# A change to a kernel

A Trainium2 kernel in Tile. Each change is traced through the code before it is run; then its result is given, and at the end why.

## The inputs

From the reference program:

~~~python
D_MODEL = 2048
BATCH = 1
SEQ = 512
DEPTH = 1
MIX_WIDTH = D_MODEL
ATTN_HEADS = 8
HEAD_DIM = 128
ATTN_WIDTH = ATTN_HEADS * HEAD_DIM
LRU_HEADS = 8
LRU_WIDTH = MIX_WIDTH - ATTN_WIDTH
LRU_BLOCK = LRU_WIDTH // LRU_HEADS
CONV_WIDTH = 4
LRU_C = 8.0
D_FF = 4 * D_MODEL
Q_BLOCK = 128
N_MOD = 6
IN_COLS = 3 * ATTN_WIDTH + 2 * LRU_WIDTH
EPS = 1e-6
kernel_name = "hymba_stickbreak_rglru_sqrelu_adaln"
_drawn_inputs = setup_inputs
def setup_inputs(seed: int = 0) -> dict:
    key = jax.random.key(seed)
    ks = jax.random.split(key, 24)
    f32 = jnp.float32
    nrm = lambda k, shape, s: jax.random.normal(k, shape, f32) * s
    u = jax.random.uniform(ks[11], (DEPTH, LRU_WIDTH), f32, 0.9, 0.999)
    a_base = u ** (1.0 / LRU_C)
    lru_lambda = jnp.log(a_base) - jnp.log1p(-a_base)
    return {
        "x": nrm(ks[0], (BATCH, SEQ, D_MODEL), 1.0),
        "c": nrm(ks[1], (BATCH, D_MODEL), 1.0),
        "w_ada": nrm(ks[2], (DEPTH, D_MODEL, N_MOD * D_MODEL), 0.5 * D_MODEL ** -0.5),
        "b_ada": nrm(ks[3], (DEPTH, N_MOD * D_MODEL), 0.02),
        "g_norm_mix": 1.0 + nrm(ks[4], (DEPTH, D_MODEL), 0.02),
        "w_in": nrm(ks[5], (DEPTH, D_MODEL, IN_COLS), D_MODEL ** -0.5),
        "w_conv": nrm(ks[6], (DEPTH, CONV_WIDTH, LRU_WIDTH), CONV_WIDTH ** -0.5),
        "b_conv": nrm(ks[7], (DEPTH, LRU_WIDTH), 0.02),
        "w_rg_a": nrm(ks[8], (DEPTH, LRU_HEADS, LRU_BLOCK, LRU_BLOCK), LRU_BLOCK ** -0.5),
        "b_rg_a": nrm(ks[9], (DEPTH, LRU_WIDTH), 0.02),
        "w_rg_x": nrm(ks[10], (DEPTH, LRU_HEADS, LRU_BLOCK, LRU_BLOCK), LRU_BLOCK ** -0.5),
        "b_rg_x": nrm(ks[12], (DEPTH, LRU_WIDTH), 0.02),
        "lru_lambda": lru_lambda,
        "g_attn_out": 1.0 + nrm(ks[13], (DEPTH, ATTN_WIDTH), 0.02),
        "g_lru_out": 1.0 + nrm(ks[14], (DEPTH, LRU_WIDTH), 0.02),
        "w_out": nrm(ks[15], (DEPTH, MIX_WIDTH, D_MODEL), MIX_WIDTH ** -0.5),
        "g_norm_mlp": 1.0 + nrm(ks[16], (DEPTH, D_MODEL), 0.02),
        "w_mlp_in": nrm(ks[17], (DEPTH, D_MODEL, D_FF), D_MODEL ** -0.5),
        "w_mlp_out": nrm(ks[18], (DEPTH, D_FF, D_MODEL), D_FF ** -0.5),
        "g_norm_final": 1.0 + nrm(ks[19], (D_MODEL,), 0.02),
    }
def setup_inputs(seed=0):
    import zlib
    import numpy as np
    out = dict(_drawn_inputs(seed))
    spreads = {}
    factors = {'g_norm_mix': 8.0,
     'b_conv': 4.353,
     'b_rg_a': 37.388,
     'b_rg_x': 30.725,
     'g_attn_out': 105.027,
     'g_lru_out': 111.875,
     'g_norm_mlp': 17.925,
     'g_norm_final': 24.5}
    for name, (base, spread) in spreads.items():
        noise = np.random.default_rng([zlib.crc32(name.encode()), seed]).standard_normal(out[name].shape)
        drawn = base * np.exp(spread * noise) if base else spread * noise
        out[name] = __import__('jax').numpy.asarray(drawn.astype(out[name].dtype))
    for name, factor in factors.items():
        out[name] = (out[name] * factor).astype(out[name].dtype)
    return out
~~~

## The kernel

This version passes the check below. Parts that the changes do not touch are left out, as marked.

~~~python
import itertools
import math
from contextlib import ExitStack
import concourse.bass as bass
import concourse.tile as tile
from concourse import bass_isa
from concourse import mybir
from concourse._compat import with_exitstack
F32 = mybir.dt.float32
F32R = mybir.dt.float32r
AF = mybir.ActivationFunctionType
ALU = mybir.AluOpType
PSUM = bass.MemoryType.PSUM
P = 128
S = 512
D = 2048
NK = D // P
HEADS = 8
AW = 1024
DFF = 8192
EPS = 1e-6
QSCALE = 128.0 ** -0.5
C_BADA = 0
C_GMIX = 96
C_GMLP = 112
C_GFIN = 128
C_GATT = 144
C_GLRU = 152
C_CONV = 160
C_BCONV = 192
C_BRA = 200
C_BRX = 208
C_LAM = 216
NPK = 224
SH1, SC1, GT1, SH2, SC2, GT2 = range(6)
URGENT = 150
EVAC = 88
PAD, SHIFT = 8, 16
BUFS = {"cb": 2, "a": 64, "ga": 2, "n": 5}
COLS = {
    "wr": 512, "wh": 512, "wl": 512, "x": 1024, "cb": 1024, "tt": 1280, "n": 512, "a": 512, "ga": 4,
    "raw": 1024, "ts": 1024, "w3": 768, "w4": 1024, "w5": 1024, "shift": SHIFT,
}
STAGES = {
    "front": ("left", {"wr": 4, "wh": 3, "wl": 3}),
    "rows": ("right", {"x": 4, "tt": 4}),
    "sums": ("right", {"ts": 2, "raw": 3, "w4": 4}),
    "mlp": ("left", {"shift": 1, "w5": 1, "w3": 6}),
}
BANKS = ["mm"] * 4 + ["z"] * 3 + ["o"]
BANKS2 = ["o"] + ["z"] * 3 + ["mm"] * 4
PBUFS = {"mm": 4, "z": 3, "o": 1}
@with_exitstack
def hybrid_layer_kernel(
    ctx: ExitStack,
    tc: tile.TileContext,
    xT: bass.AP,
    c: bass.AP,
    w_adaT: bass.AP,
    pk: bass.AP,
    w_in: bass.AP,
    w_rg: bass.AP,
    w_out: bass.AP,
    w_mlp_in: bass.AP,
    w_mlp_out: bass.AP,
    outT: bass.AP,
):
    nc = tc.nc
    sp = ctx.enter_context(tc.tile_pool(name="sp", bufs=1))
    region = {}
    pools, split_tag = {}, itertools.cycle(["w4"] * 4 + ["w5"])
    def stage(name):
        side, tags = STAGES[name]
        for tag in [t for t, (_, _, s) in pools.items() if s == side]:
            del pools[tag]
        region[side].close()
        pool = region[side].enter_context(tc.tile_pool(name=name, bufs=1, reuse_waits="tile", side=side))
        for tag, bufs in tags.items():
            pools[tag] = pool, bufs, side
            new(tag)
    pp = ctx.enter_context(tc.tile_pool(name="pp", bufs=1, space=PSUM))
    dp = ctx.enter_context(tc.tile_pool(name="dp", bufs=1, space=bass.MemoryType.DRAM))
    count = [0]
    def T(tag, dt=F32, cols=None):
        return new(next(split_tag) if tag == "w4" else tag, dt, cols)
    def new(tag, dt=F32, cols=None):
        count[0] += 1
        pool, bufs = (sp, BUFS[tag]) if tag in BUFS else pools[tag][:2]
        return pool.tile([P, cols or COLS[tag]], dt, tag=tag, name=f"{tag}_{count[0]}", bufs=bufs)
    def bank(tag):
        count[0] += 1
        return pp.tile([P, S], F32, tag=tag, name=f"ps_{tag}_{count[0]}", bufs=PBUFS[tag])
    def const(cols, name, dt=F32):
        return sp.tile([P, cols], dt, tag=name, name=name)
    act = nc.scalar.activation
    stt = nc.vector.scalar_tensor_tensor
    tt = nc.vector.tensor_tensor
    mm = nc.tensor.matmul
    def f32(ap):
        return ap.bitcast(F32)
    def low(out, full, high):
        tt(out=out, in0=full, in1=f32(high), op=ALU.subtract)
    def split(full, tag):
        h = T(tag, F32R)
        act(h, full, AF.Copy)
        lo = T(tag, F32R)
        low(lo, full, h)
        return h, lo
    vec = const(NPK, "vec")
    ones, ntri, nones_r = const(P, "ones"), const(P, "ntri", F32R), const(P, "nones_r", F32R)
    top = ctx.enter_context(tc.tile_pool(name="top", bufs=1, side="right"))
    cmask, eps, gm2 = const(P, "cmask"), const(1, "eps"), const(NK, "gm2")
    nspl, spe, shb = const(HEADS, "nspl"), const(HEADS, "spe"), const(2 * HEADS, "shb")
    mods, gm1, spl = (top.tile([P, n], F32, tag=t, name=t) for n, t in ((96, "mods"), (NK, "gm1"), (HEADS, "spl")))
    region |= {side: ctx.enter_context(ExitStack()) for side in ("right", "left")}
    new("ga")
    const(PAD, "pad")
    cb = [T("cb"), T("cb")]
    for tag in ("n", "a"):
        new(tag)
    stage("rows")
    stage("front")
    nc.scalar.dma_start(vec, pk)
    def col(base, j):
        return vec[:, base + j : base + j + 1]
    def triangles():
        nones = T("n", cols=P)
        nc.gpsimd.memset(nones, -1.0)
        ntri_f = T("n", cols=P)
        nc.gpsimd.affine_select(
            out=ntri_f, in_=nones, pattern=[[-1, P]], compare_op=ALU.is_ge, fill=0.0, base=0, channel_multiplier=1
        )
        nc.gpsimd.memset(cmask, 0.0)
        nc.gpsimd.affine_select(
            out=cmask, in_=cmask, pattern=[[1, P]], compare_op=ALU.is_gt, fill=-1e30, base=0, channel_multiplier=-1
        )
        act(ntri, ntri_f, AF.Copy)
        act(nones_r, nones, AF.Copy)
    nc.vector.memset(ones, 1.0)
    nc.vector.memset(eps, EPS)
    crow = T("tt")
    nc.sync.dma_start(crow[0:1, :1024], c[:, 1024:])
    nc.sync.dma_start(cb[0], c[:, :1024].broadcast_to([P, 1024]))
    act(cb[0], cb[0], AF.Silu)
    for i in range(2):
        v = slice(i * S, (i + 1) * S)
        ps = bank("mm")
        mm(ps, ones[0:1, :], crow[0:1, v], start=True, stop=True)
        act(cb[1][:, v], ps, AF.Silu)
    def later(ins):
        return tc.keep_in_program_order(ins)
    def mod(m, j):
        return mods[:, m * NK + j : m * NK + j + 1]
    class Rows:
        def __init__(self, *ms):
            self.todo = [(m * NK + j, q) for m in ms for j in range(NK) for q in range(2)]
            self.tiles = {}
        def load(self, n, tags):
            queue = nc.sync if tags is MID else nc.sync if tags is LATE else nc.sync
            for _ in range(n):
                if self.todo and tags:
                    i, q = self.todo.pop(0)
                    t = T(next(tags))[:, :1024]
                    later(queue.dma_start(t, w_adaT[i * P : (i + 1) * P, q * 1024 : (q + 1) * 1024]))
                    self.tiles[i, q] = t
        def row(self, m, j, tags, q=None):
            i = m * NK + j
            if q in (None, 0):
                self.ga = T("ga")
            for q_ in (0, 1) if q is None else (q,):
                if (i, q_) not in self.tiles:
                    self.load(2, tags)
                t = self.tiles.pop((i, q_))
                ins = stt(
                    out=t, in0=t, scalar=1.0, in1=cb[q_], op0=ALU.mult, op1=ALU.mult, accum_out=self.ga[:, q_ : q_ + 1],
                )
                if q is not None:
                    later(ins)
                del t
                if tags is not MID:
                    self.load(1, tags)
            if q != 0:
                stt(
                    out=mod(m, j), in0=self.ga[:, 0:1], scalar=self.ga[:, 1:2], in1=col(C_BADA, i), op0=ALU.add, op1=ALU.add,
                )
    rows, rows2 = Rows(SC1, SH1), Rows(GT1, SC2, SH2)
    MID = itertools.cycle(["x"])
    LATE = itertools.cycle(["x", "tt"])
    tags2 = [MID]
    def weights(src, tag=None, urgent=URGENT, pin=False):
        n = src.shape[-1] if len(src.shape) == 2 else src.shape[1] * src.shape[2]
        with tc.high_priority(offset=urgent):
            r = T("wr" if tag not in ("w3", "w4", "ts") else "raw")
            dst = r[:, :n] if len(src.shape) == 2 else r[:, :n].rearrange("p (a b) -> p a b", b=src.shape[2])
            dma = nc.sync.dma_start(dst, src)
            if pin:
                later(dma)
            if tag in ("w4", "ts"):
                both = T(tag, F32R)
                h, lo = both[:, :S], both[:, S : 2 * S]
            else:
                h, lo = T(tag or "wh", F32R), T(tag or "wl", F32R)
            act(h[:, :n], r[:, :n], AF.Copy)
            low(lo[:, :n], r[:, :n], h[:, :n])
        return h, lo
    class Half:
        def __init__(self, ap, tok):
            self.ap, self.tok = ap, tok
        def __getitem__(self, at):
            assert at[1] == self.tok
            return self.ap
    def mm3(out, wh, wl, ah, al, start, stop, pin=False, **kw):
        first = mm(out, wh, ah, start=start, stop=False, **kw)
        if pin:
            later(first)
        mm(out, wh, al, start=False, stop=False, **kw)
        mm(out, wl, ah, start=False, stop=stop, **kw)
    def blk(o):
        return slice(o * P, (o + 1) * P)
    class Lane:
        def __init__(self):
            self.queue, self.wait = [], 0.0
        def add(self, *gens):
            self.queue += gens
        def next(self):
            if not self.queue:
                return False
            try:
                self.wait += next(self.queue[0]) or 0.0
            except StopIteration:
                self.queue.pop(0)
            return True
        def run(self, dt):
            self.wait -= dt
            while self.wait <= 1e-6 and self.next():
                pass
            if not self.queue:
                self.wait = max(self.wait, 0.0)
        def drain(self):
            while self.next():
                pass
            self.wait = 0.0
    bg, bgl, bg2 = Lane(), Lane(), Lane()
    def tick(dt=1.0):
        for lane in (bg, bgl, bg2):
            lane.run(dt)
    def ending(load, step, ks, done, dt=0.5):
        w = [load(k) for k in ks]
        for o in range(4):
            for k, w_ in zip(ks, w):
                step(k, w_, [o])
            done(o)
            tick(dt)
    def group(banks, ks, src, operand, done, begun=(0, None)):
        def step(k, w, os=range(4)):
            for o in os:
                mm3(banks[o], w[0][:, blk(o)], w[1][:, blk(o)], *operand(k), k == ks[0], k == ks[-1])
        for i, k in enumerate(ks[:-2]):
            if i == begun[0] and begun[1]:
                begun[1]()
            step(k, weights(src(k)))
            tick()
        ending(lambda k: weights(src(k)), step, ks[-2:], done)
    def rnorm(*args):
        return list(rnorm_steps(*args))[1]
    def rnorm_steps(accs, n, ptag, tok=slice(0, S), r=None):
        m = T("n")[:, tok]
# ... lines 268 to 276 left out
        r = r_[:, tok]
        ins = act(r, ps, AF.Ln, bias=eps[:, 0:1], scale=1.0 / n)
        if ptag is None:
            later(ins)
        ins = nc.vector.tensor_scalar(out=m, in0=ps, scalar1=1.0 / n, scalar2=EPS, op0=ALU.mult, op1=ALU.add)
        if ptag is None:
            later(ins)
        act(r, r, AF.Exp, scale=-0.5)
        tt(out=m, in0=m, in1=r, op=ALU.mult)
# ... lines 286 to 288 left out
    def add_square(acc, src, tmp, first):
        if first:
            act(acc, src, AF.Square)
        else:
            act(tmp, src, AF.Square)
            tt(out=acc, in0=acc, in1=tmp, op=ALU.add)
    XR, XG = 3 * AW, 4 * AW
    acc = T("n")
    xs, xhl, hT = {}, {}, {}
    def load_x(k):
        xs[k] = T("a")
        with tc.high_priority(offset=XPRI):
            ins = nc.sync.dma_start(xs[k], xT[blk(k), :])
            if k == 0:
                later(ins)
        add_square(acc, xs[k], T("n"), k == 0)
    def prep1(k, tags):
        rows.row(SC1, k, tags)
        g = gm1[:, k : k + 1]
        stt(out=g, in0=mod(SC1, k), scalar=1.0, in1=col(C_GMIX, k), op0=ALU.add, op1=ALU.mult)
        h, lo = T("a", F32R), T("a", F32R)
        act(h, xs[k], AF.Copy, scale=g)
        stt(out=lo, in0=xs[k], scalar=g, in1=f32(h), op0=ALU.mult, op1=ALU.subtract)
        xhl[k] = h, lo
    def prep2(k):
        rows.row(SH1, k, EARLY)
        t = xs[k]
        stt(out=t, in0=t, scalar=gm1[:, k : k + 1], in1=r1, op0=ALU.mult, op1=ALU.mult)
        h, lo = T("a", F32R), T("a", F32R)
        act(h, t, AF.Identity, bias=mod(SH1, k))
        stt(out=lo, in0=t, scalar=mod(SH1, k), in1=f32(h), op0=ALU.add, op1=ALU.subtract)
        hT[k] = (h, lo)
    def copy(i, out, src):
        if i % 2:
            act(out, src, AF.Copy)
        else:
            nc.vector.tensor_copy(out, src)
    AHEAD, XPRI = 3, 42
    def weights1(k, halves=(0, 1)):
        return [weights(w_in[blk(k), XR + i * 512 : XR + (i + 1) * 512], tag="a", urgent=min(k * 28, URGENT), pin=True) for i in halves]
    RPRI = 250
    EARLY = itertools.cycle(["x", "tt"] * 3 + ["x"])
# ... lines 331 to 338 left out
    for k in range(NK):
        if k + 1 < NK:
# ... lines 341 to 344 left out
            if k + 3 == NK - 1:
                with tc.high_priority(offset=RPRI):
                    r1_gen = rnorm_steps([acc], D, None)
                    next(r1_gen)
            if k + 1 == NK - 1:
                with tc.high_priority(offset=RPRI):
                    r1 = next(r1_gen)
            prep1(k + 1, EARLY)
# ... lines 353 to 363 left out
    for o in range(8):
        t = T("a")
        act(t, banks[o], AF.Copy)
        xr_t.append(t)
    triangles()
    qk, vt, o_t = {}, {}, []
    src_qk = w_in[:, : 2 * AW].rearrange("k (a b) -> k a b", a=2)
    def src_v(k, h0, n):
        return w_in[blk(k), 2 * AW + h0 * P : 2 * AW + (h0 + n) * P]
    def qk_evac(bs, h0, os=range(4)):
        for b in os:
            h, lo = T("a", F32R), T("a", F32R)
            s = QSCALE if b < 2 else 1.0
            with tc.high_priority(offset=EVAC):
                act(h, bs[b], AF.Copy, scale=s)
                stt(out=lo, in0=bs[b], scalar=s, in1=f32(h), op0=ALU.mult, op1=ALU.subtract)
            qk[(b // 2, h0 + b % 2)] = (h, lo)
    def v_mm(bs, w, k, os=range(4)):
        (ah, al), (wh, wl) = hT[k], w
        for b in os:
            mm(bs[b], ah[:, blk(b)], wh, start=k == 0, stop=False)
            mm(bs[b], al[:, blk(b)], wh, start=False, stop=False)
            mm(bs[b], ah[:, blk(b)], wl, start=False, stop=k == NK - 1)
    v_tiles = {}
    def v_evac(bs, h0, os=range(4)):
        for b in os:
            c = slice(b % 2 * 256, b % 2 * 256 + 256)
            for p in range(2):
# ... lines 392 to 394 left out
                src = bs[b][:, p * 256 : p * 256 + 256]
                with tc.high_priority(offset=EVAC):
                    act(h[:, c], src, AF.Copy)
                    tt(out=lo[:, c], in0=src, in1=f32(h[:, c]), op=ALU.subtract)
                for hd in range(2):
# ... lines 400 to 411 left out
    def qk_group(h0, begun=(0, None)):
        bs = [bank("mm") for _ in range(4)]
        group(bs, range(NK), lambda k: src_qk[blk(k), :, h0 * P : (h0 + 2) * P], lambda k: hT[k], lambda o: qk_evac(bs, h0, [o]), begun)
    def v_group(h0):
        bs = [bank("mm") for _ in range(4)]
        load, step = lambda k: weights(src_v(k, h0, 4)), lambda k, w, os: v_mm(bs, w, k, os)
        for k in range(NK - 2):
            step(k, load(k), range(4))
            tick()
        ending(load, step, range(NK - 2, NK), lambda o: v_evac(bs, h0, [o]))
# ... lines 422 to 424 left out
    def lru_shift():
        e = spe
        lam = vec[:, C_LAM : C_LAM + HEADS]
        tc.keep_in_program_order(act(e, lam, AF.Abs))
        act(e, e, AF.Exp, scale=-1.0)
        act(e, e, AF.Ln, bias=1.0)
# ... lines 431 to 445 left out
        for o in range(HEADS):
            ins = mm(ps[:, 2 * o : 2 * o + 2], accb[:, blk(o)], ones[:, 0:2], start=True, stop=True)
            if o == 0:
                later(ins)
        nc.vector.tensor_copy(shb, ps[:, : 2 * HEADS])
        yield 1.0
# ... lines 452 to 465 left out
    def gates(o):
        y, t = conv_y[o], xr_t[o]
        hl = T("x", F32R)
        act(hl[:, :S], y, AF.Copy)
        low(hl[:, S:], y, hl[:, :S])
        wh, wl = weights(w_rg[blk(o), :])
# ... lines 472 to 500 left out
    def lru_out(o0):
        for o in range(o0, o0 + 4):
            act(xg_t[o], xg_t[o], AF.Gelu_apprx_tanh)
        yield 1.0
        for o in range(o0, o0 + 4):
            g = xg_t[o]
            tt(out=g, in0=conv_y[o], in1=g, op=ALU.mult)
            add_square(acc_l, g, T("n"), o == 0)
            yield 1.0
    acc_a = T("n")
    AT = {0: (0, 0), 1: (1, 0), 3: (1, 384), 2: (2, 0)}
    TB = [(0, 512), (512, 512), (1024, 256)]
    def cols(j, t0):
        b, off = AT[j]
        return slice(off + t0 - P * j, off + S - P * j)
    def tcols(j, t0):
        b, off = AT[j]
        return slice(TB[b][0] + off + t0 - P * j, TB[b][0] + off + S - P * j)
    def scores(hd):
        (qh, ql), (kh, kl) = qk[(0, hd)], qk[(1, hd)]
        zb = [bank("z") for _ in range(3)]
        for j in (0, 1, 3, 2):
            out = zb[AT[j][0]][:, cols(j, P * j)]
            mm3(
                out, kh[:, blk(j)], kl[:, blk(j)], qh[:, P * j :], ql[:, P * j :], j != 3, False, pin=j == 0,
                skip_group_check=True,
            )
# ... lines 528 to 536 left out
        nh, nl = T("tt", F32R), T("tt", F32R)
        with tc.high_priority(offset=EVAC):
            act(nh, e, AF.Copy)
            low(nl, e, nh)
        return zb, nh, nl
    def shares(zb, nh, nl):
        pin = True
        for part in (nh, nl):
            for j, i in ((j, i) for j in (0, 1, 3, 2) for i in range(j, 4)):
                st = ntri if i == j else nones_r
                ins = mm(
                    zb[AT[j][0]][:, cols(j, P * i)], st, part[:, tcols(i, P * i)], start=False,
                    stop=i == 3 and part is nl, skip_group_check=True,
                )
                if pin:
                    later(ins)
                pin = False
        w = T("tt")
        for b, (o, n) in enumerate(TB):
            act(w[:, o : o + n], zb[b][:, :n], AF.Exp)
        wh, wl = T("tt", F32R), T("tt", F32R)
        act(wh, w, AF.Copy)
        low(wl, w, wh)
        return w, wh, wl
    def values(hd, w, wh, wl):
        ob = bank("o")
        for j in range(4):
            vh, vl = vt[(hd, j)]
            c = tcols(j, P * j)
            mm3(ob[:, P * j :], vh, vl, wh[:, c], wl[:, c], j == 0, j == 3, pin=j == 0)
        o = T("a")
        act(o, ob, AF.Copy)
        add_square(acc_a, o, w[:, :S], hd == 0)
        o_t.append(o)
# ... lines 571 to 585 left out
    def adas(m):
        for j in range(NK):
            if tags2[0] is MID:
                rows2.row(m, j, MID)
                yield pace[0]
            else:
                for q in range(2):
                    rows2.row(m, j, LATE, q)
                    yield pace[0] / 2
        ready.add(m)
    pace = [3.2]
    def ensure(m):
        while m not in ready:
            assert bg2.next()
    mixed = {}
    def mix(k, src, gcol, r):
        stt(out=src, in0=src, scalar=gcol, in1=r, op0=ALU.mult, op1=ALU.mult)
        mixed[k] = split(src, "a")
    def attn_mix():
        r_a = rnorm([acc_a], AW, None)
        yield 2.0
        for o in range(HEADS):
            mix(o, o_t[o], col(C_GATT, o), r_a)
            yield 1.6
    def lru_mix():
        r_l = rnorm([acc_l], AW, None)
        yield 0.93
        for o in range(HEADS):
            mix(HEADS + o, xg_t[o], col(C_GLRU, o), r_l)
            yield 0.42
    def xg_group(o0, tags):
        bs = [bank(t) for t in tags]
        def evac(b):
            t = T("a")
            copy(b, t, bs[b])
            xg_t[o0 + b] = t
        group(bs, range(NK), lambda k: w_in[blk(k), XG + o0 * P : XG + (o0 + 4) * P], lambda k: hT[k], evac)
    bgl.add(lru_shift(), *[conv(o) for o in range(4)])
    bg.add(pair(0))
    qk_group(2)
    bg.drain()
    bg.add(pair(2))
    bg2.add(adas(GT1), adas(SC2), adas(SH2))
    v_group(4)
    bg.drain()
    pace[0] = 1.6
    def recurrence():
        pace[0] = 3.2
        bgl.add(*[gates(o) for o in range(4)], scans(range(4)), *[conv(o) for o in range(4, 8)])
    qk_group(4, (8, recurrence))
    bg.add(pair(4))
    qk_group(6, (8, lambda: bgl.add(*[gates(o) for o in range(4, 8)], scans(range(4, 8)))))
    bg.drain()
    bg.add(pair(6))
    xg_group(0, BANKS[:4])
    bg.drain()
    bgl.drain()
    bg.add(attn_mix())
    bgl.add(lru_out(0))
    tags2[0] = LATE
    rows2.load(5, LATE)
    xg_group(4, BANKS[4:])
    bg.drain()
    bgl.add(lru_out(4))
    bgl.add(lru_mix())
    x1 = {}
    acc1 = T("n")
    ALL = slice(0, S)
    def product(bs, src, operand, ks, tok, first=None, last=None, held=None, keep=None, each=None, part=None, urgent=URGENT):
        first = ks[0] if first is None else first
        last = ks[-1] if last is None else last
        w = {}
        def chunk(bs, k, os=range(4)):
            (wh, wl), (ah, al) = w[k], operand(k)
            for o in os:
                mm3(
                    bs[o][:, tok], wh[:, blk(o)], wl[:, blk(o)], ah[:, tok], al[:, tok], k == first, k == last,
                    skip_group_check=True,
                )
        for k in ks:
            if held is not None and k in held:
                wh, wl = held[k]
            else:
                wh, wl = weights(src(k), keep and keep.get(k), urgent)
                if keep and k in keep:
                    held[k] = (wh, wl)
            w[k] = wh, wl
            if each is None:
                chunk(bs, k)
                tick()
        if each is not None:
            for o in range(len(bs)):
                for i, k in enumerate(ks):
                    part(o, i)
                    chunk(bs, k, [o])
                    tick(0.25)
                each(o)
    def out_src(g):
        return lambda k: w_out[blk(k), g * 512 : (g + 1) * 512]
    def out_evac(outs, g, tok, held=None):
        for o in range(4):
            k = g * 4 + o
            if k not in x1:
                x1[k] = T("a")
            if held:
                xr_ = held[o // 2][:, o % 2 * S : (o % 2 + 1) * S]
            else:
                xr_ = T("n")
                nc.sync.dma_start(xr_[:, tok], xT[blk(k), tok])
            t = x1[k][:, tok]
            stt(out=t, in0=outs[o], scalar=mod(GT1, k), in1=xr_[:, tok], op0=ALU.mult, op1=ALU.add)
            add_square(acc1[:, tok], t, xr_[:, tok], k == 0)
    A_, L_ = list(range(HEADS)), list(range(HEADS, NK))
    mx = lambda k: mixed[k]
    b0, b1 = [bank(t) for t in BANKS[:4]], [bank(t) for t in BANKS[4:]]
    pace[0] = 2.2
    product(b0, out_src(0), mx, A_, ALL, 0, NK - 1)
    product(b1, out_src(1), mx, A_, ALL, 0, NK - 1)
    bgl.drain()
    pace[0] = 2.2
    product(b0, out_src(0), mx, L_, ALL, 0, NK - 1)
    ensure(GT1)
    out_evac(b0, 0, ALL)
    product(b1, out_src(1), mx, L_, ALL, 0, NK - 1)
    out_evac(b1, 1, ALL)
    b0 = [bank(t) for t in BANKS[:4]]
    product(b0, out_src(2), mx, A_, ALL, last=NK - 1)
    ensure(SC2)
    ensure(SH2)
    stage("sums")
    product(b0, out_src(2), mx, L_, ALL, first=0)
    out_evac(b0, 2, ALL)
    stage("mlp")
    stt(
        out=gm2, in0=mods[:, SC2 * NK : (SC2 + 1) * NK], scalar=1.0, in1=vec[:, C_GMLP : C_GMLP + NK],
        op0=ALU.add, op1=ALU.mult,
    )
    KP = NK // 2
    NG = DFF // 512
    HT = 256
    A, B = slice(0, HT), slice(HT, S)
    q_ = lambda i: slice(i * HT, (i + 1) * HT)
    raw_h, raw_l, fin, fin2, half2, other, sums_ = {}, {}, {}, {}, {}, {}, {}
    partD = [dp.tile([P, 6 * S], F32, name=f"part_{g}") for g in range(NG)]
    sumD = [dp.tile([P, 4 * S], F32, name=f"sum_{g}") for g in range(NG)]
    LAST = NG - 4, NG - 3
    p21D = [dp.tile([P, 2 * S], F32, name=f"p21_{g}") if g in LAST else None for g in range(NG)]
    x1D = [dp.tile([P, S], F32, name=f"x1_{k}") for k in range(NK)]
    x2D = [dp.tile([P, S], F32, name=f"x2_{k}") for k in range(4)]
    def prep_a(r2):
        for k in PAIRED:
            j, c = k % KP, k // KP
            if c == 0:
                fin[j], raw_h[j], raw_l[j] = T("a"), T("a", F32R), T("a", F32R)
            t = T("n")[:, :HT]
            stt(out=t, in0=x1[k][:, A], scalar=gm2[:, k : k + 1], in1=r2[:, A], op0=ALU.mult, op1=ALU.mult)
            h = raw_h[j][:, q_(c)]
            act(h, t, AF.Identity, bias=mod(SH2, k))
            act(fin[j][:, q_(c)], t, AF.Identity, bias=mod(SH2, k))
            stt(out=raw_l[j][:, q_(c)], in0=t, scalar=mod(SH2, k), in1=f32(h), op0=ALU.add, op1=ALU.subtract)
            yield 0.7
    def prep_b(r2):
        for k in BACK:
            j, c = k % KP, k // KP
            if c == 0:
                fin2[j] = T("a")
            t = T("n")[:, :HT]
            stt(out=t, in0=x1[k][:, B], scalar=gm2[:, k : k + 1], in1=r2[:, B], op0=ALU.mult, op1=ALU.mult)
            hl = T("a", F32R)
            act(hl[:, q_(0)], t, AF.Identity, bias=mod(SH2, k))
            act(fin2[j][:, q_(c)], t, AF.Identity, bias=mod(SH2, k))
            stt(out=hl[:, q_(1)], in0=t, scalar=mod(SH2, k), in1=f32(hl[:, q_(0)]), op0=ALU.add, op1=ALU.subtract)
            (half2 if c else other)[j] = hl
            yield 0.8
    def sums():
        for j in range(KP)[::-1]:
            f1, f2 = fin[j], fin2[j]
            s12, s34 = T("n"), T("n")
            tt(out=s12[:, q_(0)], in0=f2[:, q_(0)], in1=f2[:, q_(1)], op=ALU.subtract)
            tt(out=s34[:, q_(0)], in0=f1[:, q_(0)], in1=f2[:, q_(0)], op=ALU.subtract)
            tt(out=s12[:, q_(1)], in0=s12[:, q_(0)], in1=f1[:, q_(0)], op=ALU.subtract)
            tt(out=s34[:, q_(1)], in0=f1[:, q_(1)], in1=s12[:, q_(1)], op=ALU.add)
            sums_[j] = [split(t, "a") for t in (s12, s34)]
            yield 3.0 if j > 4 else 1.0
    def norm3(tok, prep, ptag):
        yield 5.0
        rnorm([acc1], D, ptag, tok, r2)
        yield 0.5
        yield from prep(r2)
    def in_src(f0):
        return lambda k: w_mlp_in[blk(k), f0 : f0 + 512]
    def keep_parts(g, r11, r12, r22, r21, dt=1.0):
        for n, r in enumerate((r11, r12, r22, r21)):
            if g:
                act(r, r, AF.Relu)
            act(r, r, AF.Square)
            if n < 3 or p21D[g]:
                for i, t in enumerate(split(r, "a")):
                    dst = (
                        partD[g].rearrange("p (b f i t) -> p b f i t", b=2, f=3, i=2)[:, :, n, i, :] if n < 3
                        else p21D[g].rearrange("p (b i t) -> p b i t", b=2, i=2)[:, :, i, :]
                    )
                    nc.gpsimd.dma_start(dst, f32(t).rearrange("p (b t) -> p b t", b=2))
            yield dt
        dst = sumD[g].rearrange("p (b n t) -> p b n t", b=2, n=4)
        s1, s2 = T("a"), T("a")
        for n, (out, i0, i1, op) in enumerate((
            (s1, r21, r22, ALU.subtract), (s2, s1, r11, ALU.subtract), (r11, r11, r21, ALU.subtract),
            (r12, r12, s2, ALU.add),
        )):
            tt(out=out, in0=i0, in1=i1, op=op)
            nc.gpsimd.dma_start(dst[:, :, n, :], out.rearrange("p (b t) -> p b t", b=2))
            yield dt
    def hold_parts(g, r11, r12, r22, r21):
        out = {}
        for n, r in (("11", r11), ("12", r12), ("22", r22), ("21", r21)):
            act(r, r, AF.Relu)
            act(r, r, AF.Square)
            if n != "21":
                out[n] = split(r, "a")
            yield 0.8
        s1, s2 = T("a"), T("a")
        for n, o, i0, i1, op in (
            ("s1", s1, r21, r22, ALU.subtract), ("s2", s2, s1, r11, ALU.subtract), ("s3", r11, r11, r21, ALU.subtract),
            ("s4", r12, r12, s2, ALU.add),
        ):
            tt(out=o, in0=i0, in1=i1, op=op)
            if n == "s1":
                out[n] = split(s1, "a")
                yield 0.8
            elif n == "s4":
                for n, o in (("s2", s2), ("s3", r11), ("s4", r12)):
                    out[n] = split(o, "a")
                    yield 0.8
        for b in range(2):
            pairs[2 * g + b] = {n: tuple(t[:, q_(b)] for t in ts) for n, ts in out.items()}
    def relu_half(bs):
        rs = T("a"), T("a")
        for r, b in zip(rs, bs):
            act(r, b, AF.Relu)
        return rs
    PAIRED = [k for j in range(KP) for k in (j, j + KP)]
    BACK = [k for j in range(KP)[::-1] for k in (j, j + KP)]
    def halves(bs):
        return [b[:, q_(i)] for b in bs for i in range(2)]
    def half_product(bs, src, operand, ks, held, keep={}):
        for k in ks:
            wh, wl = held[k] if k in held else weights(src(k), keep.get(k, "w4"))
            if k in keep:
                held[k] = wh, wl
            ah, al = operand(k)
            for o, out in enumerate(halves(bs)):
                mm3(
                    out, wh[:, blk(o)], wl[:, blk(o)], ah, al, k == ks[0] and o % 2 == 0, k == ks[-1],
                    skip_group_check=True,
                )
            tick()
    def mixed_half(tok):
        return lambda k: [t[:, tok] for t in mixed[k]]
    def h2_half(tok):
        def of(k):
            j, c = k % KP, k // KP
            if tok.start == 0:
                return raw_h[j][:, q_(c)], raw_l[j][:, q_(c)]
            side = half2 if c else other
            while j not in side:
                assert bg.next()
            return side[j][:, q_(0)], side[j][:, q_(1)]
        return of
    r2 = T("n")
    order = A_ + L_
    x3 = [T("ts") for _ in range(2)]
    for i, t in enumerate(x3):
        nc.sync.dma_start(
            t.rearrange("p (b t) -> p b t", b=2),
            xT[(12 + 2 * i) * P : (14 + 2 * i) * P, :].rearrange("(b p) t -> p b t", p=P),
        )
    b2 = [bank("z") for _ in range(2)]
    held = {}
    half_product(b2, out_src(3), mixed_half(A), order, held, dict(zip(order[8:], ["w3"] * 3 + ["w4"] * 5)))
    out_evac(halves(b2), 3, A, x3)
    b2 = [bank("mm") for _ in range(2)]
    for k in range(12):
        nc.gpsimd.dma_start(x1D[k], x1[k])
    bg.add(norm3(A, prep_a, "o"))
    half_product(b2, out_src(3), mixed_half(B), order[::-1], held)
    bg.drain()
    with tc.high_priority(offset=URGENT):
        out_evac(halves(b2), 3, B, x3)
    for k in range(12, NK):
        nc.gpsimd.dma_start(x1D[k], x1[k])
    b2 = [bank("z"), bank("mm")]
    bg.add(norm3(B, prep_b, "z"), sums())
    held = {}
    half_product(b2, in_src(0), h2_half(A), PAIRED, held, dict(zip(PAIRED[6:], ["w3"] * 3 + ["ts"] * 2 + ["w4"] * 5)))
    r11, r12 = relu_half(b2)
    b2 = [bank("o"), bank("mm")]
    half_product(b2, in_src(0), h2_half(B), BACK, held)
    r21, r22 = relu_half(b2)
    bg.add(keep_parts(0, r11, r12, r22, r21, 0.7))
    SETW, SETE = 200, 330
    def operands(src):
        with tc.high_priority(offset=SETW):
            r = T("raw")
            nc.sync.dma_start(r.rearrange("p (c f) -> p c f", c=2), src)
            t = T("ts")
            tt(
                out=t[:, : 2 * HT].rearrange("p (a b) -> p a b", a=2),
                in0=r[:, HT : 3 * HT].rearrange("p (a b) -> p a b", a=2),
                in1=r[:, q_(0)].unsqueeze(1).broadcast_to([P, 2, HT]), op=ALU.add,
            )
            h, lo = T("w3", F32R), T("w3", F32R)
            act(h, r[:, HT:], AF.Copy)
            tt(out=t[:, q_(2)], in0=t[:, q_(0)], in1=r[:, q_(2)], op=ALU.add)
            tt(out=t[:, q_(3)], in0=t[:, q_(2)], in1=r[:, q_(3)], op=ALU.add)
            low(lo, r[:, HT:], h)
            out = {n: (h[:, q_(i)], lo[:, q_(i)]) for i, n in enumerate(("11", "22", "21"))}
            h, lo = T("w4", F32R), T("w4", F32R)
            act(h, t, AF.Copy)
            low(lo, t, h)
            for i, n in enumerate(("t1", "t3", "t2", "t4")):
                out[n] = h[:, q_(i)], lo[:, q_(i)]
        return out
    PRODUCTS = [("11", "11"), ("s2", "t2"), ("12", "21"), ("s3", "t3"), ("s1", "t1"), ("s4", "22"), ("22", "t4")]
    turn = itertools.cycle(["z"] * 3 + ["mm"] * 4 + ["o"])
    loaded = [None]
    def strassen(src, acts, after=None, pre=None, before=None, js=range(8)):
        bs = [bank(next(turn)) for _ in PRODUCTS]
        if pre:
            n, ts = pre
            with tc.high_priority(offset=SETE):
                for b, t in zip(bs, ts):
                    act(b, t, AF.Copy)
                for b, t in zip(bs[5:], load_pre(n, (5, 6), nc.scalar)):
                    act(b, t, AF.Copy)
        if before:
            loaded[0] = before()
        for j in js:
            w, a = operands(src(j)), acts(j)
            for b, (an, wn) in zip(bs, PRODUCTS):
                (ah, al), (wh, wl) = a[an], w[wn]
                for i in range(2):
                    out, st = b[:, q_(i)], j == js[0] and i == 0 and not pre
                    kw = dict(skip_group_check=True)
                    mm(out, wh[:, blk(i)], ah, start=st, stop=False, **kw)
                    mm(out, wh[:, blk(i)], al, start=False, stop=False, **kw)
                    mm(out, wl[:, blk(i)], ah, start=False, stop=j == js[-1], **kw)
            if after:
                after(j)
            tick()
        return bs
    def combine(bs, c, u, u2, u3):
        p1, p6, p2, p7, p5, p3, p4 = bs
        act(c, p1, AF.Copy)
        tt(out=u2, in0=p6, in1=c, op=ALU.add)
        tt(out=c, in0=p2, in1=c, op=ALU.add)
        tt(out=u3, in0=p7, in1=u2, op=ALU.add)
        tt(out=u, in0=p5, in1=u3, op=ALU.subtract)
        tt(out=u2, in0=p5, in1=u2, op=ALU.subtract)
        tt(out=u2, in0=p3, in1=u2, op=ALU.add)
        tt(out=u3, in0=p4, in1=u3, op=ALU.add)
        return c, u2, u, u3
    def acts_in(j):
        while j not in sums_:
            assert bg.next()
        rh, rl, (s12, s34) = raw_h[j], raw_l[j], sums_[j]
        return {
            "11": (rh[:, q_(0)], rl[:, q_(0)]), "12": (rh[:, q_(1)], rl[:, q_(1)]),
            "22": (half2[j][:, q_(0)], half2[j][:, q_(1)]),
            "s1": (s12[0][:, q_(0)], s12[1][:, q_(0)]), "s2": (s12[0][:, q_(1)], s12[1][:, q_(1)]),
            "s3": (s34[0][:, q_(0)], s34[1][:, q_(0)]), "s4": (s34[0][:, q_(1)], s34[1][:, q_(1)]),
        }
    pairs, loaded_s = {}, {}
    def load_pair(p):
        g, b = p // 2, p % 2
        ts = [T("a", F32R) for _ in range(3)]
        for f, t in enumerate(ts):
            nc.sync.dma_start(f32(t), partD[g][:, (b * 3 + f) * S : (b * 3 + f + 1) * S])
        ss = [T("a", F32R) for _ in range(2)]
        for i, t in enumerate(ss):
            nc.sync.dma_start(f32(t), sumD[g][:, (b * 2 + i) * S : (b * 2 + i + 1) * S])
        loaded_s[p] = ss
        pairs[p] = {n: (t[:, q_(0)], t[:, q_(1)]) for n, t in zip(("11", "12", "22"), ts)}
    def split_pair(p):
        for i, t in enumerate(loaded_s.pop(p)):
            h = T("a", F32R)
            act(h, f32(t), AF.Copy)
            low(t, f32(t), h)
            for n in range(2):
                pairs[p][f"s{2 * i + n + 1}"] = h[:, q_(n)], t[:, q_(n)]
    def acts_out(q):
        p = ORDER[q]
        while p not in pairs:
            assert bg.next()
        return pairs[p]
    NO, NP = 4, DFF // 256
    parts = [
        (0, range(8)), (1, range(8)), (2, range(8)), (3, range(16)), (2, range(8, 16)), (1, range(8, 16)), (0, range(8, 24)),
        (1, range(16, 24)), (2, range(16, 24)), (3, range(16, 28)), (0, range(24, NP)), (1, range(24, NP)), (2, range(24, NP)),
    ]
    final = range(28, NP)
    ORDER = [28, 29, 0, 1, 2, 3, 30, 31] + list(range(4, 28))
    sets = [p for _, ps in parts for p in ps]
    todo = {}
    for q, p in enumerate(ORDER):
        if p < NP - 4:
            use = sets.index(q)
            todo.setdefault(use - 7 - q % 8 + q % 8 * 3 // 2, []).append((load_pair, p))
            todo.setdefault(use - 2, []).append((split_pair, p))
    at = itertools.count(-8)
    def after_set():
        for f, p in todo.get(next(at), []):
            f(p)
    LEAD, row = 3, ["n"]
    def ada_late(m):
        def load(i):
            t = T(row[0])
            tc.keep_in_program_order(nc.sync.dma_start(t, w_adaT[(m * NK + i // 4) * P : (m * NK + i // 4 + 1) * P, i % 4 * S : (i % 4 + 1) * S]))
            return t
        ts = [load(i) for i in range(LEAD)]
        for i in range(4 * NK):
            t, q = ts.pop(0), i % 4
            if i + LEAD < 4 * NK:
                ts.append(load(i + LEAD))
            yield pace[0]
            if q == 0:
                ga = T("ga")
            stt(
                out=t, in0=t, scalar=1.0, in1=cb[q // 2][:, q % 2 * S : (q % 2 + 1) * S], op0=ALU.mult, op1=ALU.mult,
                accum_out=ga[:, q : q + 1],
            )
# ... lines 1017 to 1025 left out
    for g in range(1, NG):
# ... lines 1027 to 1029 left out
        bs = strassen(lambda j: w_pair[j][:, :, g * 512 : (g + 1) * 512], acts_in, last, js=range(KP)[:: -1 if g == 1 else 1])
        with tc.high_priority(offset=SETE):
            r = [T("a") for _ in range(4)]
            q11, q12, q22, q21 = combine(bs, *r)
            rs = q12, q11, q21, q22
        bg.add((keep_parts if g < NG - 2 else hold_parts)(g, *rs))
    row[0] = "a"
    prodD = [[dp.tile([P, S], F32, name=f"prod_{n}_{i}") for i in range(7)] for n in range(NO)]
# ... lines 1038 to 1040 left out
    def load_pre(n, js, queue=nc.gpsimd):
        ts = [T("n") for _ in js]
        for t, j in zip(ts, js):
            queue.dma_start(t, prodD[n][j])
        return ts
    def quarters(n, q11, q12, q22, q21):
        for i in range(2):
            for q, o, tok in ((q11, 2, A), (q12, 0, A), (q22, 0, B), (q21, 2, B)):
                yield n * 4 + o + i, tok, q[:, q_(i)]
    yD = [dp.tile([P, S], F32, name=f"y_{i}") for i in range(4)]
    p21 = {}
    nxt = None
    def load_x2(ks, src):
        for k in ks:
            x2[k] = T("a")
            nc.gpsimd.dma_start(x2[k], src[k])
    for i, (n, ps) in enumerate(parts):
        seen = {m for m, _ in parts[: i + 1]}
        left = [m for m, _ in parts[i + 1 :]]
        def before():
            if left and left[0] in seen:
                return left[0], load_pre(left[0], range(5))
        def after(p, n=n, early=(ps[4],) if n not in left and n < NO - 1 else ()):
            after_set()
            if p in early:
                load_x2(range(n * 4, n * 4 + 4), x1D)
            if i == len(parts) - 1 and p == ps[5]:
                load_x2(range(12, NK), x1D)
        src = lambda q: w_blocks[ORDER[q] // 2][ORDER[q] % 2][:, :, n * 512 : (n + 1) * 512]
        bs = strassen(src, acts_out, after, nxt, before, ps)
        nxt = loaded[0]
        if n not in left:
            ensure(GT2)
            cs = [T("cb"), T("cb")]
            qs = [t[:, j * S : (j + 1) * S] for t in cs for j in range(2)]
            with tc.high_priority(offset=SETE):
                qs = combine(bs, *qs)
            if n == NO - 1:
                for q, d in zip(qs, yD):
                    nc.gpsimd.dma_start(d, q)
                continue
            if acc2 is None:
                acc2 = T("a")
            with tc.high_priority(offset=SETW):
                for k, tok, q in quarters(n, *qs):
                    t = x2[k][:, tok]
                    stt(out=t, in0=q, scalar=mod(GT2, k), in1=t, op0=ALU.mult, op1=ALU.add)
                for k, q in zip(range(n * 4, n * 4 + 4), qs):
                    add_square(acc2, x2[k], q, k == 0)
                    if n == 0:
                        nc.gpsimd.dma_start(x2D[k], x2[k])
        else:
            with tc.high_priority(offset=SETE):
                for j, b in enumerate(bs):
                    t = T("a")
# ... lines 1096 to 1098 left out
    NF = DFF // P
# ... lines 1100 to 1102 left out
    ys = [T("n") for _ in range(4)]
    for t, d in zip(ys, yD):
        nc.sync.dma_start(t, d)
    for k, tok, q in quarters(NO - 1, *ys):
        act(b4[k % 4][:, tok], q, AF.Copy)
    for p in final:
        t = T("a", F32R)
# ... lines 1110 to 1112 left out
    def hid_half(tok):
        def of(f):
            p, c = f // 4 * 2 + f % 2, f // 2 % 2
            h, lo = pairs[p][("11", "12")[c]] if tok.start == 0 else pairs[p]["22"] if c else p21[p]
            return Half(h, tok), Half(lo, tok)
        return of
    def outp_src(g):
        return lambda k: w_mlp_out[blk(k), g * 512 : (g + 1) * 512]
    def mlp_evac(bs, k0, tok, os=None):
        for o in range(len(bs)) if os is None else os:
            k = k0 + o
            t = x2[k][:, tok]
            stt(out=t, in0=bs[o][:, tok], scalar=mod(GT2, k), in1=t, op0=ALU.mult, op1=ALU.add)
    rp = {}
    def square(tok, k):
        q = T("ts" if k < 14 else "cb")
        act(q[:, tok], x2[k][:, tok], AF.Square)
        sq[k] = q
    def sums(tok, k):
        if k == 11:
            rp[tok.start] = bank("z")
        mm(rp[tok.start][:, tok], ones, sq[k][:, tok], start=k == 11, stop=k == NK - 1)
    sq = {11: acc2}
    def norm4(tok):
        rnorm(None, D, rp[tok.start], tok, rf)
        yield 1.0
        for k in range(NK):
            t = x2[k][:, tok]
            stt(out=t, in0=t, scalar=col(C_GFIN, k), in1=rf[:, tok], op0=ALU.mult, op1=ALU.mult)
            (nc.scalar if k % 2 else nc.sync).dma_start(outT[blk(k), tok], t)
            yield 0.7
    held = {}
    tags = ["w4"] * 3 + ["w3"] * 2 + ["w4"] * 2 + ["w3"]
    product(b4, outp_src(3), hid_half(A), last, A, -1, -1, held=held, keep=dict(zip(last, tags)))
    mlp_evac(b4, 12, A)
    for k in range(12, NK):
        square(A, k)
    def part(o, i):
        if o == 0 and i == 3:
            for k in range(11, NK):
                sums(A, k)
            bg.add(norm4(A))
        if o > 0 and i == 3:
            sums(B, 10 + o)
    def each(o):
        mlp_evac(b4, 12, B, [o])
        square(B, 12 + o)
# ... lines 1160 to 1165 left out
TABLES = [
# ... lines 1167 to 1173 left out
def place_tables(nc):
    block = max(nc.main_func.blocks, key=lambda b: len(b.instructions))
    special = set().union(*(fs for _, fs in TABLES))
    todo = list(block.instructions)
    uses = [(n, i.func) for n, i in enumerate(todo) if i.opcode == "Activation" and i.func in special]
    at, done, before = 0, {}, -1
# ... lines 1180 to 1184 left out
        before = uses[at - 1][0]
# ... lines 1186 to 1193 left out
    for x in out:
        if isinstance(x, tuple):
            x = nc.scalar.preload_act_table_set(x[1]).ins
        made.append(x)
    names = {x.name for x in made if x.opcode == "LoadActFuncSet"}
    for b in nc.main_func.blocks:
        if b is not block and any(i.name in names for i in b.instructions):
# ... lines 1201 to 1219 left out
def kernel(**inputs):
# ... lines 1221 to 1224 left out
    from concourse.bass_utils import run_bass_kernel_spmd as _run
    nc = _bacc.Bacc("TRN2", target_bir_lowering=False, num_devices=1)
    arrays, args = {}, []
    for name, a in _layout(inputs).items():
        a = _np.ascontiguousarray(a)
        arrays[f"in_{name}_dram"] = a
        args.append(nc.dram_tensor(f"in_{name}_dram", a.shape, _mybir.dt.from_np(a.dtype), kind="ExternalInput").ap())
    args.append(nc.dram_tensor("out_0_dram", (D, S), F32, kind="ExternalOutput").ap())
    with _tile.TileContext(nc) as tc:
        hybrid_layer_kernel(tc, *args)
    place_tables(nc)
# ... lines 1236 to 1238 left out
~~~

## The check

Each version is built for the chip and then run in the instruction-level simulator with its race detector on. The run must end, and the outputs must be finite and agree with the reference within bounds. A version can fail by a data race, a semaphore race, a deadlock, NaN or inf, wrong values, a read of memory that it has not written, or a refusal by the build. The simulator fills memory that was never written with NaN and refuses most reads of bytes that still belong to an earlier tile. Tile gives a tile its slot at its first write; tiles of one tag take their slots in the order in which the code first writes them, while other ready work may be reordered; a deadlock over slots is found when the kernel is built.

## Change 1, to the kernel above

~~~diff
--- before.py
+++ after.py
@@ -100,9 +100,11 @@
         return ap.bitcast(F32)
     def low(out, full, high):
         tt(out=out, in0=full, in1=f32(high), op=ALU.subtract)
-    def split(full, tag):
+    def split(full, tag, late=False):
         h = T(tag, F32R)
-        act(h, full, AF.Copy)
+        ins = act(h, full, AF.Copy)
+        if late:
+            tc.keep_in_program_order(ins)
         lo = T(tag, F32R)
         low(lo, full, h)
         return h, lo
@@ -720,6 +722,7 @@
         out=gm2, in0=mods[:, SC2 * NK : (SC2 + 1) * NK], scalar=1.0, in1=vec[:, C_GMLP : C_GMLP + NK],
         op0=ALU.add, op1=ALU.mult,
     )
+    SETW, SETE = 200, 330
     KP = NK // 2
     NG = DFF // 512
     HT = 256
@@ -765,8 +768,8 @@
             tt(out=s34[:, q_(0)], in0=f1[:, q_(0)], in1=f2[:, q_(0)], op=ALU.subtract)
             tt(out=s12[:, q_(1)], in0=s12[:, q_(0)], in1=f1[:, q_(0)], op=ALU.subtract)
             tt(out=s34[:, q_(1)], in0=f1[:, q_(1)], in1=s12[:, q_(1)], op=ALU.add)
-            sums_[j] = [split(t, "a") for t in (s12, s34)]
-            yield 3.0 if j > 4 else 1.0
+            sums_[j] = [split(t, "a", late=False) for t in (s12, s34)]
+            yield 3.0 if j > 2 else 2.0
     def norm3(tok, prep, ptag):
         yield 5.0
         rnorm([acc1], D, ptag, tok, r2)
@@ -821,8 +824,9 @@
             pairs[2 * g + b] = {n: tuple(t[:, q_(b)] for t in ts) for n, ts in out.items()}
     def relu_half(bs):
         rs = T("a"), T("a")
-        for r, b in zip(rs, bs):
-            act(r, b, AF.Relu)
+        with tc.high_priority(offset=SETE):
+            for r, b in reversed(list(zip(rs, bs))):
+                tc.keep_in_program_order(act(r, b, AF.Relu))
         return rs
     PAIRED = [k for j in range(KP) for k in (j, j + KP)]
     BACK = [k for j in range(KP)[::-1] for k in (j, j + KP)]
@@ -883,7 +887,6 @@
     half_product(b2, in_src(0), h2_half(B), BACK, held)
     r21, r22 = relu_half(b2)
     bg.add(keep_parts(0, r11, r12, r22, r21, 0.7))
-    SETW, SETE = 200, 330
     def operands(src):
         with tc.high_priority(offset=SETW):
             r = T("raw")
~~~

### Trace

1. The hunks, in order.
   - `split` gains `late=False`; its Copy is kept in program order only if `late` is true.
   - `SETW, SETE = 200, 330` moves up, from after the first half products to before `KP`.
   - `sums()` passes `late=False` and yields `3.0 if j > 2 else 2.0` instead of `3.0 if j > 4 else 1.0`. This alters where its tag "a" and "n" tiles fall in program order.
   - `relu_half` runs at priority `SETE`, takes the two banks in reverse and keeps each Relu in program order. It touches two "a" tiles and banks of "z", "mm" and "o".

2. `split`: does any caller pass `late=True`? The only call that names it is `split(t, "a", late=False)`; the others use the default. The Copy is therefore the same instruction as before, writing an F32R "a" tile from SBUF on ScalarE. The keyword changes nothing.

3. `SETW, SETE`: who reads them, and when? `relu_half` reads `SETE` when it is called after the first `half_product(b2, in_src(0), ...)`, long after the new assignment. `operands`, `strassen` and the later blocks read the same values. This closes.

4. `relu_half`: could the reversal exchange data? `reversed(list(zip(rs, bs)))` keeps each r with its own bank, and the return value is still `rs`. So r11 comes from `b2[0]` and r12 from `b2[1]`. The first write of r12's tile now precedes r11's, so they take slots in that order. Both are written with nothing between them, and neither needs the other. ScalarE reading fp32 from PSUM is legal, and the banks' matmuls precede the Relus in program order. The Relu instructions use data already produced by earlier matmuls, so keeping them in order adds no visible backward edge. No fault here.

5. `sums()`: how does the new pacing move the work? The `bg` lane is emptied before `bg.add(norm3(B, prep_b, "z"), sums())`, so its wait is 0. Each of the 16 chunks of the first half product ticks 1.0.
   - Tick 1: wait −1, `yield 5.0`, wait 4. Tick 5: wait 0, `rnorm`, wait 0.5.
   - Tick 6: first `prep_b` item, +0.8, wait 0.3. At 0.8 per item, tick 16 ends with 14 items done and wait 0.7.
   - The second product: tick 17 item 15, wait 0.5; tick 18 item 16, wait 0.3.
   - Tick 19: wait −0.7, `norm3` ends, `sums` does j=7, +3, wait 2.3. Tick 22: j=6. Tick 25: j=5. Tick 28: j=4.
   - Before the change, j=4 yielded 1.0, so j=3, 2, 1, 0 came at ticks 29 to 32, and `sums` had done every j when the product ended.
   - Now j=4 yields 3.0: j=3 comes at tick 31, wait 2.3, and tick 32 leaves 1.3. Three j remain.

6. Is a sum missing when `strassen` for g=1 needs it? Its js run 7 to 0 and it ticks after each. Tick 33: wait 0.3. Tick 34: j=2, wait 1.3. Tick 36: j=1. Tick 38: j=0, wait 1.3. The set for j=2 is built before tick 38, j=1 before tick 39 and j=0 before tick 40. All are present; `while j not in sums_` would force them otherwise. Values are unaffected.

7. Where does `keep_parts(0, ..., 0.7)` fall now? It is queued behind `sums` and has eight yields: four in its first loop, four in its second.
   - Before: tick 33 starts it at −0.7, two steps, wait 0.7; ticks 34 and 35 one each; tick 36 two; ticks 37 and 38 one each. Eight steps by tick 38, before `combine` of g=1 at tick 40.
   - Now: tick 39 wait 0.3; tick 40 wait −0.7, `sums` ends, two steps (r11, r12), wait 0.7. `strassen` ends. Six steps remain when `combine(bs, *r)` writes its four new "a" tiles.

8. Does tag "a", with `BUFS["a"]` of 64, hold that? Live tiles at that point, in program order:
   - `raw_h` 8, `raw_l` 8, `half2` 8. `acts_in` reads all of them for every g up to NG−1.
   - `sums_`: two splits of two tiles for each of 8 j, so 32, also read for every g.
   - Together 24 + 32 = 56, needed until g = 15.
   - r11, r12, r22, r21 of g=0: 4, all still read by the remaining steps (`tt(out=out, in0=i0, in1=i1, op=op)` uses r21, r22, r11 and r12). Total 60.
   - `r = [T("a") for _ in range(4)]`, written by `combine` as c, u2, u3 and u: 4. Total 64.
   `fin`, `fin2`, `other`, `x1` and `mixed` have had their last access, so they are not counted. The "a" tile made at the start by `new` is never written and takes no slot.

9. What is the next first write on "a"? It is step 3 of `keep_parts(0)`: n=2, `split(r22, "a")`, whose `h = T(tag, F32R)` is the 65th tile. Which of the 64 can be released before it?
   - The 56 wait for later `strassen` groups, whose `combine` tiles come later on the same tag.
   - The four old r tiles wait for the later steps of `keep_parts(0)`, which need s1 and s2, themselves "a" tiles after this one.
   - The four `combine` tiles are read by `keep_parts(1)`, queued behind `keep_parts(0)`; its splits also come later on the tag.
   Every holder waits for an instruction that comes after the blocked write or needs a slot after it.

10. Could reordering rescue it? `combine` has priority 330, but priority is not the cause: tiles of one tag are first written in code order, and `combine`'s four precede the split. So no schedule lets the split go first.

11. Did the earlier pacing avoid this? With `keep_parts(0)` finished at tick 38, its r tiles are releasable before `combine` writes. Inside it, 56 + 4 plus a split of 2 is 62, and with s1 and s2 also 62. That fits in 64, so the count agrees with the earlier version.

12. Left-out lines: 1027 to 1029, just before `strassen`, include the definition of `last`. They are not shown. A drain of `bg` there would empty the lane earlier; nothing printed shows one, and the verdict rests on the printed lines.

13. Weighing. The Relu reversal, the moved constants and `late=False` close. No read lacks a writer and no value changes. The slower `sums` pacing leaves `keep_parts(0)` two steps into eight when `combine` fills the last four of 64 "a" slots, and the next split then waits on tiles that only later work frees. The forecast is a slot deadlock, found at the build.

Verdict before the run: it deadlocks (chance of passing: 14 in 100).

### Result

The version deadlocked.

~~~text
DeadlockException: Deadlock detected!
Tile a_1671_8145 (needed by I-8146, InstActivation from kernel.py::105) is waiting for a slot of tag 'a' of pool 'sp' (bufs=64); all of that tag's slots are held by a_1395_6587, a_1396_6588, a_1400_6612, a_1401_6613, a_1407_6654, a_1408_6655, a_1414_6684, a_1415_6685, a_1423_6731, a_1424_6732, a_1430_6761, a_1431_6762, a_1437_6791, a_1438_6792, a_1446_6838, a_1447_6839, a_1473_7006, a_1481_7037, a_1491_7085, a_1500_7132, a_1507_7162, a_1516_7209, a_1523_7239, a_1524_7243, a_1525_7244, a_1532_7282, a_1535_7304, a_1536_7306, a_1537_7308, a_1538_7310, a_1541_7354, a_1542_7356, a_1543_7358, a_1544 [cut]
Tile ps_o_1737_8616 (needed by I-8642, InstMatmult from kernel.py::933) is waiting for a slot of tag 'o' of pool 'pp' (bufs=1); all of that tag's slots are held by ps_o_1658_8081.
Tile ps_z_1738_8617 (needed by I-8648, InstMatmult from kernel.py::933) is waiting for a slot of tag 'z' of pool 'pp' (bufs=3); all of that tag's slots are held by ps_z_1659_8082, ps_z_1660_8083, ps_z_1661_8084.
Tile ps_mm_1741_8620 (needed by I-8666, InstMatmult from kernel.py::933) is waiting for a slot of tag 'mm' of pool 'pp' (bufs=4); all of that tag's slots are held by ps_mm_1662_8085, ps_mm_1663_8086, ps_mm_1664_8087, ps_mm_1736_8615.
Tile w3_1767_8806 (needed by I-8808, InstActivation from kernel.py::901) is waiting for a slot of tag 'w3' of pool 'mlp' (bufs=6); all of that tag's slots are held by w3_1745_8626, w3_1746_8627, w3_1753_8686, w3_1754_8687, w3_1761_8748, w3_1762_8749.
Tile w4_1764_8755 (needed by I-8757, InstTensorTensor from kernel.py::102) is waiting for a slot of tag 'w4' of pool 'sums' (bufs=4); all of that tag's slots are held by w4_1747_8632, w4_1748_8633, w4_1755_8692, w4_1756_8693.
Tile ts_1773_8865 (needed by I-8866, InstTensorTensor from kernel.py::895) is waiting for a slot of tag 'ts' of pool 'sums' (bufs=2); all of that tag's slots are held by ts_1760_8746, ts_1766_8804.
[cut]
~~~

## Trying a fix

Steps 8 and 9 found it. `a_1671_8145`, needed by I-8146 in `split`, is `split(r22, "a")` in `keep_parts(0)`, drawn after group 2's banks `ps_o_1658_8081` to `ps_mm_1664_8087` and its first set; all 64 slots of "a" are held, though the printed holder list is cut. A repair must queue all of `keep_parts(0)` before `combine` of group 1.

~~~diff
--- before.py
+++ after.py
@@ -1032,4 +1032,5 @@
         last = (lambda j: after_set()) if g == NG - 1 else None
         bs = strassen(lambda j: w_pair[j][:, :, g * 512 : (g + 1) * 512], acts_in, last, js=range(KP)[:: -1 if g == 1 else 1])
+        bg.drain()
         with tc.high_priority(offset=SETE):
             r = [T("a") for _ in range(4)]
~~~

`bg.drain()` traces the six remaining steps before the four tiles of `combine`. Then 56 lasting tiles, four r tiles and at most two more before s1 and s2, or s1 and s2 themselves, make 62 of 64, and all but the 56 are released without later work. From group 2 on, eight ticks already finish the eight steps, so the drain adds nothing. The new `sums` pacing and the Relu order stay. The remaining risk is work that left-out lines put on `bg`, or a second fault hidden by the deadlock. Chance of passing: 86 in 100.

The patched version passed the check.

The run confirms that the wait on tag "a" is gone; the patched version was not run on a chip. The drain cures the fault and keeps the new pacing and Relu order. It gives up spreading six steps over group 2's ticks. "must queue all of `keep_parts(0)`" asks too much: after step six no new "a" tile is written, so the first six suffice.

## Why change 1 failed

The rule comes from the check: tiles of one tag are first written in code order, from a fixed number of slots. So tiles whose release needs later first writes on the same tag must not fill it. Before the change, `yield 3.0 if j > 4 else 1.0` ended `sums()` early enough for `keep_parts(0, ...)` to make its last "a" tile before `combine` wrote its four.

On a chip. The build stops while the instructions are being ordered, so no program exists and nothing reaches a chip.

The trace in hindsight. Steps 7 to 9 decided it, and they hold: a recount of the ticks and tiles agrees.

Step 12 left open whether the unprinted lines before `strassen` empty the lane. The failing run settles that they do not: the blocked Copy comes right after g=2's banks and first operands. Step 4's closing of the Relu order is consistent with the patched version, which keeps that order and passes.

To carry over. When a change alters what a background generator yields, recount the ticks to find which of its steps now fall after the next first writes on a shared tag, and add up the live tiles there against `bufs`.
